# A change to a kernel

A Trainium2 kernel in raw Bass. Each change is traced through the code before it is run; then its result is given, and at the end why.

## The inputs

From the reference program:

~~~python
D_MODEL = 1024
BATCH = 1
SEQ = 512
DEPTH = 1
CHUNK = 64
EPS = 1e-6
ATTN_HEADS = 16
ATTN_KV_HEADS = 4
HEAD_DIM = 64
WINDOW = 128
WINDOW_CHUNKS = WINDOW // CHUNK
ROPE_THETA = 10000.0
Q_W = ATTN_HEADS * HEAD_DIM
KV_W = ATTN_KV_HEADS * HEAD_DIM
SSD_INNER = 2 * D_MODEL
SSD_HEAD_DIM = 64
SSD_HEADS = SSD_INNER // SSD_HEAD_DIM
SSD_GROUPS = 4
SSD_HPG = SSD_HEADS // SSD_GROUPS
SSD_STATE = 128
SSD_CONV = 4
BC_W = SSD_GROUPS * SSD_STATE
SSD_CONV_DIM = SSD_INNER + 2 * BC_W
D_FF = 2816
FFN_CONV = 3
IN_WIDTHS = (Q_W, KV_W, KV_W, SSD_INNER, SSD_CONV_DIM, SSD_HEADS, D_MODEL, D_MODEL)
D_IN = sum(IN_WIDTHS)
kernel_name = "hybrid_swa_sink_ssd_convffn_block"
_drawn_inputs = setup_inputs
def setup_inputs(seed: int = 0) -> dict:
    key = jax.random.key(seed)
    ks = jax.random.split(key, 24)
    nrm = lambda k, shape, scale: jax.random.normal(k, shape, jnp.float32) * scale
    gain = lambda k, n: 1.0 + nrm(k, (DEPTH, n), 0.05)
    dt0 = jnp.exp(jax.random.uniform(ks[6], (DEPTH, SSD_HEADS), jnp.float32,
                                     math.log(1e-3), math.log(1e-1)))
    offsets = jax.random.randint(ks[1], (BATCH, 1), 0, 4096, dtype=jnp.int32)
    return {
        "x": nrm(ks[0], (BATCH, SEQ, D_MODEL), 1.0),
        "positions": offsets + jnp.arange(SEQ, dtype=jnp.int32)[None, :],
        "mix_pre_norm": gain(ks[2], D_MODEL),
        "w_in": nrm(ks[3], (DEPTH, D_MODEL, D_IN), D_MODEL ** -0.5),
        "attn_sinks": nrm(ks[4], (DEPTH, ATTN_HEADS), 0.5),
        "ssd_conv_w": nrm(ks[5], (DEPTH, SSD_CONV, SSD_CONV_DIM), SSD_CONV ** -0.5),
        "ssd_conv_b": nrm(ks[7], (DEPTH, SSD_CONV_DIM), 0.02),
        "ssd_dt_bias": dt0 + jnp.log(-jnp.expm1(-dt0)),
        "ssd_a_log": jnp.log(jax.random.uniform(ks[8], (DEPTH, SSD_HEADS), jnp.float32, 1.0, 16.0)),
        "ssd_d": 1.0 + nrm(ks[9], (DEPTH, SSD_HEADS), 0.05),
        "ssd_norm": gain(ks[10], SSD_INNER),
        "w_attn_out": nrm(ks[11], (DEPTH, Q_W, D_MODEL), Q_W ** -0.5),
        "w_ssd_out": nrm(ks[12], (DEPTH, SSD_INNER, D_MODEL), SSD_INNER ** -0.5),
        "w_out": nrm(ks[13], (DEPTH, D_MODEL, D_MODEL), D_MODEL ** -0.5),
        "mix_post_norm": gain(ks[14], D_MODEL),
        "ffn_pre_norm": gain(ks[15], D_MODEL),
        "w_up": nrm(ks[16], (DEPTH, D_MODEL, 2 * D_FF), D_MODEL ** -0.5),
        "ffn_conv_w": nrm(ks[17], (DEPTH, FFN_CONV, 2 * D_FF), FFN_CONV ** -0.5),
        "ffn_conv_b": nrm(ks[18], (DEPTH, 2 * D_FF), 0.02),
        "w_down": nrm(ks[19], (DEPTH, D_FF, D_MODEL), D_FF ** -0.5),
        "ffn_post_norm": gain(ks[20], D_MODEL),
    }
def setup_inputs(seed=0):
    import zlib
    import numpy as np
    out = dict(_drawn_inputs(seed))
    spreads = {}
    factors = {'attn_sinks': 8.0, 'ffn_conv_b': 3.464}
    for name, (base, spread) in spreads.items():
        noise = np.random.default_rng([zlib.crc32(name.encode()), seed]).standard_normal(out[name].shape)
        drawn = base * np.exp(spread * noise) if base else spread * noise
        out[name] = __import__('jax').numpy.asarray(drawn.astype(out[name].dtype))
    for name, factor in factors.items():
        out[name] = (out[name] * factor).astype(out[name].dtype)
    return out
~~~

## The kernel

This version passes the check below. Parts that the changes do not touch are left out, as marked.

~~~python
from contextlib import ExitStack
import concourse.bass as bass
from concourse import mybir
F32 = mybir.dt.float32
F32R = mybir.dt.float32r
I32 = mybir.dt.int32
ALU = mybir.AluOpType
ACT = mybir.ActivationFunctionType
AX_X = mybir.AxisListType.X
P = 128
EPS = 1e-6
ROPE_THETA = 10000.0
# ... lines 13 to 16 left out
def hybrid_block(nc, x, positions, mix_pre_norm, w_in, attn_sinks, ssd_conv_w, ssd_conv_b, ssd_dt_bias,
                 ssd_a_log, ssd_d, ssd_norm, w_attn_out, w_ssd_out, w_out, mix_post_norm,
                 ffn_pre_norm, w_up, ffn_conv_w, ffn_conv_b, w_down, ffn_post_norm, out):
    S, D = x.shape[1], x.shape[2]
    NT, KD = S // P, D // P
    NG = 4
    HD, QH = 64, 4
    SH = 8
    QW, KW = QH * HD, HD
    XW = SH * HD
    BLK = 2048
    QKV = QW + 2 * KW
    NH = NG * SH
    QKV0 = QKV + NH
    HALF = HD // 2
    INNER, STATE_W = NG * XW, NG * P
# ... lines 33 to 41 left out
    FF = w_down.shape[1]
    KF = FF // P
    XT = (INNER + 2 * STATE_W) // P
    KI = INNER // P
# ... lines 46 to 48 left out
    PER_G = 7
    NR1 = KI + KD + 2 * KF + FTAPS * 2 * KF - P
    N_C1 = PER_G * NG
# ... lines 52 to 59 left out
    with ctx:
        def sb(name, shape, dt=F32, where=ctx):
            return where.enter_context(nc.sbuf_tensor(name, shape, dt))
        def sem(name):
            return ctx.enter_context(nc.semaphore(name))
# ... lines 65 to 69 left out
        oT = sb("oT", [P, KD, S])
        yT = sb("yT", [P, KI, S])
        ident = sb("ident", [P, P])
        par = sb("par", [P, 2, P])
# ... lines 74 to 78 left out
        gctx = ExitStack()
# ... lines 80 to 84 left out
        tri = sb("tri", [P, P], where=gctx)
        above_f = sb("above_f", [P, P], where=gctx)
        qkv_sb = sb("qkv_sb", [P, NT, QKV0], where=gctx)
        qk_rot = sb("qk_rot", [P, NT, QW + 2 * KW], where=gctx)
        rtmp = sb("rtmp", [P, QW + KW], where=gctx)
        va = sb("va", [P, NT + 1, HD], where=gctx)
# ... lines 91 to 94 left out
        conv = sb("conv", [P, 6, S], where=gctx)
        tanh_c = sb("tanh_c", [P, 2, S], where=gctx)
        x_tok = sb("x_tok", [P, NT, XW], where=gctx)
        decay_m = sb("decay_m", [P, SH, P], where=gctx)
        c_dec = sb("c_dec", [P, SH, P], where=gctx)
        sums_bc = sb("sums_bc", [P, SH, P], where=gctx)
        grow_bc = sb("grow_bc", [P, SH, P], where=gctx)
        probs = sb("probs", [P, QH, P], where=gctx)
# ... lines 103 to 109 stand in the diff
        dec = sb("dec", [P, 3, NT, NH], where=gctx)
# ... lines 111 to 116 stand in the diff
        prow = early[:, 0:3 * P].rearrange("p (a b) -> p a b", a=3)
        nrow = early[0:KD, 3 * P:4 * P]
        posi = early[0:NT, 4 * P:5 * P].bitcast(I32)
        inv = early[:, 5 * P:5 * P + HALF]
        gctx.close()
# ... lines 122 to 124 left out
        rhi = sb("rhi", [P, KF, S], F32R)
        rlo = sb("rlo", [P, KF, S], F32R)
        gt = sb("gt", [P, 2, S])
# ... lines 128 to 133 left out
        normw = oT[:, 0:4, :].rearrange("p a b -> p (a b)").rearrange("p (w d) -> p w d", w=2)
        ps = ctx.enter_context(nc.psum_tensor("ps", [P, 8, 512], F32))
        S_ = {}
        for name in (
            "x_in0", "x_in1", "x_in2", "x_in3", "consts_in", "par_in", "par2_in", "posT_ok", "pool_c", "loaded0", "loaded1", "hi_done", "lo_done", "blk_done",
            "band_zero", "dve_chain", "pool_chain", "xsq", "rstd", "xn", "xT_mm", "u_plain", "uhi_ok", "u_ok", "u2_ok", "parT_mm", "par_ok",
            "ang_ok", "rope_tab", "hp_ok",
# ... lines 141 to 147 stand in the diff
            "up_mm", "ftap", "fconv", "ftanh", "f_ok", "fhi_ok", "flo_ok", "fpar_ok", "dn_mm", "e_sq", "e_rstd", "e_ok", "stored",
        ):
# ... lines 150 to 154 left out
        def bank(b, n=512):
            return ps[:, b, 0:n]
        def plain(t):
            return two(work[:, 2 * t:2 * t + 2, :]).rearrange("p (k c) -> p k c", k=KD)
        def tile_done(eng, G, f):
            if f % 2 == 0:
                eng.wait_ge(s["conv_mm"], G * 3 + (f // 2 + 1))
# ... lines 162 to 167 stand in the diff
        def conv_col(G, f):
            return G + INNER // P if f == 0 else G + (INNER + STATE_W) // P if f == 1 else G * 4 + f - 2
        def group_heads(G):
            return slice(G * SH, (G + 1) * SH)
        def qkv_width(G):
            return QKV if G else QKV0
        def loaded_by(i, q, per=PER_G):
            return 64 * (i * per + q // 2 + 1)
        @block.sync
        def _(sp):
            def put(n, pieces):
                if n >= 2:
                    sp.wait_ge(s["lo_done"], n - 1)
# ... lines 181 to 189 left out
            def late_parameters():
# ... lines 191 to 195 left out
                at = 0
# ... lines 197 to 293 left out
        def _(pool):
            chain = [0]
            def link(ins):
                chain[0] += 1
                ins.then_inc(s["pool_chain"], 1)
                pool.wait_ge(s["pool_chain"], chain[0])
# ... lines 300 to 317 left out
            count = [HALF + 3]
# ... lines 319 to 347 left out
            pool.tensor_scalar(w0[:, NA:2 * NA], w1[:, NA:2 * NA], -1.0, 1.5707963267948966, ALU.mult, ALU.add).then_inc(s["ang_ok"], 1)
            def root_y(G):
# ... lines 350 to 352 left out
                pool.tensor_tensor(small[:, 20:24], small[:, 20:24], small[:, 0:1].to_broadcast([P, NT]), ALU.pow).then_inc(s["root_ok"], 1)
            def group(G):
                if G:
                    root_y(G - 1)
                view = lambda b: b[:, :].rearrange("p (h d) -> p h d", h=SH)
                for t in range(NT - 1):
                    T = G * NT + t
                    pool.wait_ge(s["decay_ok"], 1)
                    pool.wait_ge(s["st_mm"], G * (NT - 1) + t)
                    pool.wait_ge(s["xdt_ok"], T + 1)
                    pool.tensor_tensor(view(xdtd), view(xdt), dec[:, 0, t, group_heads(G)].unsqueeze(2).to_broadcast([P, SH, HD]),
# ... lines 364 to 370 stand in the diff
            for G in range(NG):
                group(G)
            root_y(NG - 1)
            for k in range(KD - 2):
                pool.wait_ge(s["mg_hi"], k + 1)
                pool.tensor_tensor(ulo[:, k, :], oT[:, k, :], uhi[:, k, :].bitcast(F32), ALU.subtract).then_inc(s["mg_lo"], 1)
# ... lines 377 to 393 left out
        def _(act):
            def hi(sl, landed, n_next, width=BLK, into=None):
                act.wait_ge(loaded[sl], landed)
                if n_next is not None:
                    act.wait_ge(s["blk_done"], n_next)
                act.activation(whi[sl][:, 0:width] if into is None else into, raw[sl][:, 0:width], ACT.Copy).then_inc(s["hi_done"], 1)
# ... lines 400 to 422 left out
            act.activation(fcw[:, :, :].rearrange("p k t -> p (k t)")[:, 0:P], ps[:, 3, NR1:NR1 + P], ACT.Copy).then_inc(s["par_ok"], 1)
# ... lines 424 to 430 left out
            for h in range(2):
                rows = slice(h * HD, (h + 1) * HD)
                act.activation(skip[rows, :], hp[rows, 2, :].rearrange("p (f a) -> p f a", a=2)[:, :, h], ACT.Copy).then_inc(s["hp_ok"], 1)
            def mean_y(G):
                act.wait_ge(s["norm_mm"], G + 1)
                act.wait_ge(s["root_ok"], G)
                act.activation(small[:, 16:20], ps[:, 7, 0:NT], ACT.Copy, scale=1.0 / XW).then_inc(s["mean_ok"], 1)
            def square_y(G):
# ... lines 439 to 444 stand in the diff
                    hi(q % 2, 64 * (q // 2 + 1), G * PER_G + j, width)
                def tap(f):
                    tile_done(act, G, f)
                    at = conv_col(G, f)
                    act.activation(conv[:, f, :], bank(4 + f % 4), ACT.Identity, scale=cw[:, TAPS - 1, at:at + 1],
                                   bias=cw[:, TAPS, at:at + 1]).then_inc(s["tapped"], 1)
                def tanh(f):
                    act.wait_ge(s["conv_ok"], G * 6 + (f + 1))
                    act.activation(tanh_c[:, f % 2, :], conv[:, f, :], ACT.Tanh).then_inc(s["tanhed"], 1)
                def tok(f):
                    act.wait_ge(s["tok_mm"], G * 5 + (f + 1))
                    if f == 0:
                        act.activation(b_tok[:, :], bank(TOK_BANK[0]), ACT.Copy).then_inc(s["tok_sb"], 1)
                    else:
                        act.activation(x_tok[:, :, (f - 1) * P:f * P], bank(TOK_BANK[f]).rearrange("p (t c) -> p t c", t=NT),
                                       ACT.Copy).then_inc(s["tok_sb"], 1)
                def gains(t, half):
                    T = G * NT + t
# ... lines 463 to 466 left out
                    for h in range(4 * half, 4 * half + 4):
                        at = G * SH + h
# ... lines 469 to 475 left out
                def skip_x(f):
                    act.wait_ge(s["hp_ok"], 3)
                    act.wait_ge(s["tok_mm"], G * 5 + f + 2)
                    act.activation(conv[:, 2 + f, :], conv[:, 2 + f, :], ACT.Copy,
                                   scale=skip[:, G * 4 + f:G * 4 + f + 1]).then_inc(s["skip_ok"], 1)
# ... lines 481 to 548 left out
                for t in range(NT):
                    T = G * NT + t
                    def softmax_exp():
                        act.wait_ge(s["smx"], T + 1)
                        act.wait_ge(s["pT_mm"], T)
# ... lines 554 to 557 left out
                    def tanh_gate(f):
                        if f % 2 == 0:
                            act.wait_ge(s["z_mm"], G * 2 + f // 2 + 1)
                        else:
                            act.wait_ge(s["blk_done"], G * PER_G + 6 + f // 2)
                        if f < 2:
                            act.wait_ge(s["silu_ok"], G * 6 + 5 + f)
                        else:
# ... lines 566 to 574 stand in the diff
                        for f in range(1, 4):
                            skip_x(f)
                    if t == 2:
# ... lines 578 to 583 stand in the diff
                    act.activation(pT[:, :, :].rearrange("p h l -> p (h l)"), bank(4), ACT.Copy).then_inc(s["pT_sb"], 1)
                    if t < NT - 1:
# ... lines 586 to 608 stand in the diff
                    else:
# ... lines 610 to 625 stand in the diff
                    n = i * 6 + (N_C2 + q)
                    hi((q + 1) % 2, 64 * (i * 3 + ((N_C2 + q + 1) // 2 + 1)), n)
                    if j == 0:
                        for m in range(2):
                            if m == 0:
                                act.wait_ge(s["gb_mm"], i * 2 + (r + 1))
                            else:
                                act.wait_ge(s["blk_done"], n + 1)
                            act.wait_ge(s["so_ok"], i * 4 + 2 * r)
                            act.activation(tga[m], bank(4 + m), ACT.Tanh, scale=0.5).then_inc(s["gb_tanh"], 1)
            act.wait_ge(s["blk_done"], N_D - 2)
            for k in range(KD):
                act.wait_ge(s["so_ok"], k + 1)
                act.activation(uhi[:, k, :], oT[:, k, :], ACT.Copy).then_inc(s["mg_hi"], 1)
# ... lines 640 to 659 left out
            def h_norm(t):
                act.wait_ge(s["h_rstd"], t + 1)
                act.activation(two(work[:, 2 * t:2 * t + 2, :]), resid[:, t, :], ACT.Copy,
                               scale=small[:, 36 + t:37 + t]).then_inc(s["hn_ok"], 1)
# ... lines 664 to 723 left out
        def _(dve):
            links = {"n": 0, "base": 0}
            def link(ins):
                links["n"] += 1
                ins.then_inc(s["dve_chain"], 1)
                dve.wait_ge(s["dve_chain"], links["base"] + links["n"])
            def lo(sl, done, width=BLK, h=None, into=None):
                dve.wait_ge(s["hi_done"], done)
                h = whi[sl][:, 0:width] if h is None else h
                dve.tensor_tensor(wlo[sl][:, 0:width] if into is None else into, raw[sl][:, 0:width], h.bitcast(F32),
                                  ALU.subtract).then_inc(s["lo_done"], 1)
            def heads(a, n, w):
                return a.unsqueeze(2).to_broadcast([P, n, w])
# ... lines 737 to 808 left out
            def gate_y(G):
                dve.wait_ge(s["zg_ok"], G * 4 + 4)
                dve.wait_ge(s["y_done"], G * NT + NT)
                for f in range(4):
                    y = yT[:, G * 4 + f, :]
                    dve.tensor_tensor(y, y, zg[:, f, :], ALU.mult).then_inc(s["gated"], 1)
            def sum_squares(G):
                dve.wait_ge(s["squared"], G * 4 + 4)
                for a, b in ((2, 3), (4, 5), (2, 4)):
                    ins = dve.tensor_tensor(conv[:, a, :], conv[:, a, :], conv[:, b, :], ALU.add)
                    if b != 4:
                        link(ins)
                    else:
                        ins.then_inc(s["sq_ok"], 1)
# ... lines 823 to 828 left out
                    dve.tensor_tensor(y, y, roots, ALU.mult).then_inc(s["yn_ok"], 1)
            def group(G):
                Q0 = PER_G * G
                sinkg = sinks[:, G * QH:(G + 1) * QH].rearrange("p (b a) -> p a b", a=2)
                def lo_next(j, width=BLK):
                    lo((Q0 + j + 1) % 2, G * PER_G + (j + 2), width)
                def taps(f):
                    dve.wait_ge(s["tapped"], G * 6 + (f + 1))
                    at = conv_col(G, f)
# ... lines 838 to 882 left out
                lo_next(4)
                taps(4)
                silu(3)
# ... lines 886 to 891 stand in the diff
                    c = slice(t * P, (t + 1) * P)
                    def gate(f):
                        dve.wait_ge(s["ztanh"], G * 4 + f + 1)
# ... lines 895 to 905 stand in the diff
                        sc = ps[:, 4:6, 0:2 * P].rearrange("p a (b k) -> p a b k", b=2)
                        mx = sm[:, 1, :].rearrange("p (a b) -> p a b", a=2)
                        if t == 0:
                            link(dve.memset(sc[0:64, :, :, 64:P], MASKED))
                        link(dve.tensor_reduce(sm[:, 0, :].rearrange("p (a b) -> p a b", a=2), sc, AX_X, ALU.max))
                        link(dve.tensor_tensor(mx, sm[:, 0, :].rearrange("p (a b) -> p a b", a=2), sinkg, ALU.max))
                        link(dve.tensor_scalar(sm[:, 2, :], sm[:, 1, :], -1.0, None, ALU.mult))
                        dve.tensor_tensor(sm[:, 3, :].rearrange("p (a b) -> p a b", a=2), sinkg, mx, ALU.subtract).then_inc(s["smx"], 1)
                    def divide():
                        dve.wait_ge(s["sexp"], (T + 1) * (QH + 1))
                        link(dve.tensor_tensor(sm[:, 2, :], sm[:, 0, :], sm[:, 3, :], ALU.add))
                        link(dve.reciprocal(sm[:, 3, :], sm[:, 2, :]))
                        dve.tensor_tensor(probs[:, :, :], probs[:, :, :], heads(sm[:, 3, :], QH, P), ALU.mult).then_inc(s["p_ok"], 1)
                    def times_dt():
                        dve.wait_ge(s["y_mm"], T)
# ... lines 921 to 995 stand in the diff
                for q in range(6):
                    r, j = divmod(q, 3)
                    n = i * 6 + (N_C2 + q)
                    lo((q + 1) % 2, n + 2)
                    if j == 2:
                        for m in range(2):
# ... lines 1002 to 1004 left out
                            else:
                                dve.wait_ge(s["blk_done"], n + 1)
# ... lines 1007 to 1009 left out
                            dve.tensor_tensor(o_, o_, gt[:, m:m + 1, :], ALU.add).then_inc(s["so_ok"], 1)
# ... lines 1011 to 1083 left out
            for t in range(NT - 1):
# ... lines 1085 to 1088 left out
                dve.scalar_tensor_tensor(out=wt, in0=wt, scalar=small[:, 48 + t:49 + t], in1=resid[:, t, :],
                                         op0=ALU.mult, op1=ALU.add).then_inc(s["e_ok"], 1)
            t = NT - 1
            for h in range(2):
                dve.wait_ge(s["e_sq"], NT + h)
                link(dve.tensor_tensor(work[:, 2 * t + h, :], bank(2 * t + h), normw[:, 1, 512 * h:512 * h + 512], ALU.mult))
            dve.wait_ge(s["e_rstd"], NT)
            for h in range(2):
                dve.scalar_tensor_tensor(out=work[:, 2 * t + h, :], in0=work[:, 2 * t + h, :], scalar=small[:, 48 + t:49 + t],
                                         in1=resid[:, t, 512 * h:512 * h + 512], op0=ALU.mult, op1=ALU.add).then_inc(s["e_ok"], 1)
        @block.tensor
# ... lines 1100 to 1113 stand in the diff
                pe.matmul(o, al, wh, start=False, stop=False)
                return pe.matmul(o, ah, wl, start=False, stop=last)
# ... lines 1116 to 1184 left out
            def products(G, t, weights, moving, first, last):
                for h in range(SH):
                    r = slice((h % 2) * HD, (h % 2 + 1) * HD)
                    ins = pe.matmul(ps[r, 2 + t % 2, (h // 2) * P:(h // 2 + 1) * P], weights[:, h * HD:(h + 1) * HD],
                                    moving[:, h, :], start=first if t == 0 else first and h < 2, stop=last if t == 0 else last and h >= SH - 2)
                return ins
            def diagonal(G, t):
                T = G * NT + t
                pe.wait_ge(s["m_ok"], T + 1)
                pe.wait_ge(s["xdt_ok"], T + 1)
                if t == 0:
                    pe.wait_ge(s["y_done"], max(T - 1, 0))
                    pe.wait_ge(s["tok_sb"], G * 5 + 1)
                products(G, t, xdt, decay_m, t == 0, True).then_inc(s["y_mm"], 1)
            def turn_p(G, t):
                pe.wait_ge(s["p_ok"], G * NT + t + 1)
                for h in range(QH):
                    ins = pe.transpose(ps[:, 4, h * P:(h + 1) * P], probs[:, h, :], ident[:, :])
                ins.then_inc(s["pT_mm"], 1)
            def weigh_values(G, t):
# ... lines 1205 to 1217 stand in the diff
                for t in range(NT):
                    ins = pe.matmul(ps[:, 7, t:t + 1], conv[:, 2, t * P:(t + 1) * P], ones[:, 0:1], start=True, stop=True)
                ins.then_inc(s["norm_mm"], 1)
            def group(G):
                Q0 = PER_G * G
                def block_ready(j):
                    pe.wait_ge(s["lo_done"], G * PER_G + (j + 1))
                    return (Q0 + j) % 2
                def before_tile(t):
# ... lines 1227 to 1230 left out
                    elif t == 2:
                        pe.wait_ge(s["y_done"], G * NT - 1)
                    else:
                        pe.wait_ge(s["y_done"], G * NT)
                for h in range(2):
# ... lines 1236 to 1238 left out
                    sl = block_ready(h)
                    wh, wl = (w[sl][:, 0:4 * qkv_width(G)].rearrange("p (k n) -> p k n", k=4) for w in (whi, wlo))
                    for t in range(NT):
# ... lines 1242 to 1245 left out
                        for k in range(4):
                            ins = tokens(bank(t, qkv_width(G)), uhi[:, 4 * h + k, c], ulo[:, 4 * h + k, c], wh[:, k, :], wl[:, k, :],
                                         h == 0 and k == 0, h == 1 and k == 3)
                        if t == NT - 1:
                            ins.then_inc(s["blk_done"], 1)
# ... lines 1251 to 1256 stand in the diff
                        elif h == 0 and t == 2:
                            weigh_values(G - 1, NT - 1)
                if G:
                    norm_sums(G - 1)
                def conv_tiles(j):
                    sl = block_ready(j)
# ... lines 1263 to 1273 stand in the diff
                            pe.wait_ge(s["conv_ok"], G * 6 + (f - 3))
                        features(4 + f % 4, sl, m, u).then_inc(s["conv_mm"] if m == 0 else s["blk_done"], 1)
                conv_tiles(2)
                pe.wait_ge(s["qkv_sb"], G * NT + NT)
# ... lines 1278 to 1289 left out
                def tok(f):
                    pe.wait_ge(s["silu_ok"], G * 6 + (1 if f == 0 else f + 2))
# ... lines 1292 to 1295 left out
                    elif f == 2:
                        pe.wait_ge(s["decay_ok"], 1)
# ... lines 1298 to 1304 stand in the diff
                def z_tile(f):
                    if f == 0:
                        pe.wait_ge(s["qkT_sb"], G * 3 + 1)
                    elif f == 1:
                        pe.wait_ge(s["tok_sb"], G * 5 + 2)
                    else:
                        pe.wait_ge(s["zg_ok"], G * 4 + f - 1)
                    sl = block_ready(5 + f // 2)
# ... lines 1313 to 1333 stand in the diff
                    for h in range(QH):
                        b, o = 4 + h % 2, (h // 2) * P
                        ins = pe.matmul(ps[:, b, o:o + P], qB[:, h, c], kB[:, c], start=True, stop=True)
                    ins.then_inc(s["s_mm"], 1)
                    if t == 0:
                        for f in range(2, 5):
# ... lines 1340 to 1362 stand in the diff
            def gate_a(i, first=False):
                n = i * 2 + N_C1
                if first:
                    pe.wait_ge(s["zg_ok"], NG * 4)
                pe.wait_ge(s["lo_done"], n + 1)
# ... lines 1368 to 1386 stand in the diff
            gate_a(0, True)
            with pe.Fori(1, NG) as i:
# ... lines 1389 to 1395 stand in the diff
                    r, j = divmod(q, 3)
                    pe.wait_ge(s["lo_done"], i * 6 + (N_C2 + q + 1))
                    if j == 0:
                        pe.wait_ge(s["gb_tanh"], i * 4 + 2 * r)
                        features(4, q % 2, 0, u).then_inc(s["gb_mm"], 1)
                        features(5, q % 2, 1, u).then_inc(s["blk_done"], 1)
                    elif j == 1:
                        pe.wait_ge(s["so_ok"], i * 4 + 2 * r)
                        y = lambda k: (rhi[:, k, :], rlo[:, k, :])
                        features(6, q % 2, 0, y, True, False)
                        features(7, q % 2, 1, y, True, False).then_inc(s["blk_done"], 1)
                    else:
                        pe.wait_ge(s["split_lo"], KD + KI)
                        y = lambda k: (rhi[:, KD + k, :], rlo[:, KD + k, :])
                        features(6, q % 2, 0, y, False, True).then_inc(s["so_mm"], 1)
                        features(7, q % 2, 1, y, False, True).then_inc(s["blk_done"], 1)
            def all_tokens(n, n0, acts_hi, acts_lo, tile_ok, bank_ok, done, between=lambda t, b: None):
                def part(b, k, t, halves=range(2)):
                    wh, wl = tiles(whi[b % 2][:, :], 2), tiles(wlo[b % 2][:, :], 2)
                    c = slice(t * P, (t + 1) * P)
# ... lines 1416 to 1422 left out
                def ready(b):
                    pe.wait_ge(s["lo_done"], n0 + b + 1)
# ... lines 1425 to 1463 left out
            half = slice(0, S // 2), slice(S // 2, S)
# ... lines 1465 to 1511 left out
~~~

## The check

Each version is built for the chip and then run in the instruction-level simulator with its race detector on. The run must end, and the outputs must be finite and agree with the reference within bounds. A version can fail by a data race, a semaphore race, a deadlock, NaN or inf, wrong values, a read of memory that it has not written, or a refusal by the build. The simulator fills memory that was never written with NaN and refuses most reads of bytes that still belong to an earlier tile. The race detector takes semaphore waits and drains, with what follows from them, as order. Queue order serves between TensorE's matmuls and transposes, except in the row-tile case below; on another engine it does not order a compute instruction's write after an earlier compute instruction's read, whatever the distance. It also counts as data races, when nothing orders them, two engines on one PSUM bank and 32-partition quadrant, reads included; two matmuls from different row tiles of one tiling mode into one bank and quadrant; and two Pool instructions in which different Q7 cores both read or both write the same 16 partitions, the cores being counted from each operand's start partition. A wait on an engine's compute instruction covers its earlier compute instructions. Most reads of SBUF or PSUM bytes last written under another tensor's name are refused, padding included.

## Change 1, to the kernel above

~~~diff
--- before.py
+++ after.py
@@ -103,7 +103,6 @@
         pT = sb("pT", [P, QH, P], where=gctx)
         zg = sb("zg", [P, 4, S], where=gctx)
         ones = sb("ones", [P, P], where=gctx)
-        cb_m = sb("cb_m", [P, P], where=gctx)
         sum_s = sb("sum_s", [P, NT, NH], where=gctx)
         adt = sb("adt", [P, NT * NH], where=gctx)
         dt_s = sb("dt_s", [P, NT, NH], where=gctx)
@@ -111,6 +110,7 @@
         state = sb("state", [P, XW], where=gctx)
         xdtd = sb("xdtd", [P, XW], where=gctx)
         sm = sb("sm", [P, 4, QH], where=gctx)
+        cb_m = qkv_sb[:, :, 0:P]
         dtw = decay_m[:, 0:6, :]
         sum_rows = decay_m[:, 6:8, :]
         early = zg[:, 0:2, :].rearrange("p a b -> p (a b)")
@@ -141,7 +141,7 @@
             "qkv_mm", "qkv_sb", "roped", "va_ok", "dtabs", "dtexp", "dt_ok", "decay_mm", "decay_ok",
             "qkT_mm", "qkT_sb", "conv_mm", "tapped", "conv_ok", "tanhed", "silu_ok", "tok_mm", "tok_sb",
             "rows_ok", "rows_out", "sums_in", "grow_in", "fell", "lexp", "grown", "skip_ok", "cb_mm", "cbm_ok", "s_mm", "smx", "sexp", "p_ok", "z_mm", "ztanh", "zg_ok",
-            "m_ok", "pT_mm", "pT_sb", "y_mm", "y_done", "xdt_ok", "xdtd_ok", "st_mm", "st_ok", "gated", "squared", "sq_ok",
+            "m_ok", "pT_mm", "pT_sb", "off_mm", "scaled", "y_mm", "y_done", "xdt_ok", "xdtd_ok", "st_mm", "st_ok", "gated", "squared", "sq_ok",
             "norm_mm", "mean_ok", "root_ok", "roots_out", "roots_in", "yn_ok", "o_mm", "o_sb",
             "split_hi", "split_lo", "ga_mm", "ga_tanh", "at_mm", "at_ok", "gb_mm", "gb_tanh", "so_mm", "so_ok",
             "mg_hi", "mg_lo", "mg_lo2", "res_in", "out_mm", "d_sq", "d_rstd", "d_h", "h_sq", "h_rstd", "hn_ok", "hT_mm", "h_plain", "h_hi", "h_ok",
@@ -162,6 +162,7 @@
             else:
                 eng.wait_ge(s["blk_done"], G * PER_G + (3 + f // 2))
         TOK_BANK = (2, 1, 3, 7, 6)
+        O_ORDER = (1, 2, 3, 4, 5, 0, 6, 7)
         cw = par[:, 0, 0:NCP].rearrange("p (k t) -> p k t", k=TAPS + 1)
         root_scr = nc.dram_tensor("roots_scratch", (NG, P, NT), F32).ap()
         sum_scr = nc.dram_tensor("sum_rows_scratch", (2, P, P), F32).ap()
@@ -364,7 +365,11 @@
                                        ALU.mult).then_inc(s["xdtd_ok"], 1)
                     pool.wait_ge(s["grow_in"], 16 * (G * (NT - 1) + t + 1))
                     pool.wait_ge(s["silu_ok"], G * 6 + 2)
-                    pool.wait_ge(s["y_mm"], T + 1 if t else T)
+                    if t:
+                        pool.wait_ge(s["scaled"], G * (NT - 2) + t)
+                    else:
+                        pool.wait_ge(s["y_mm"], T)
+                        pool.wait_ge(s["lo_done"], G * PER_G + 7)
                     pool.tensor_tensor(c_dec[:, :, :], grow_bc[:, :, :],
                                        conv[:, 1, (t + 1) * P:(t + 2) * P].unsqueeze(1).to_broadcast([P, SH, P]),
                                        ALU.mult).then_inc(s["grown"], 1)
@@ -439,6 +444,8 @@
                 for f in range(4):
                     act.wait_ge(s["gated"], G * 4 + f + 1)
                     act.activation(conv[:, 2 + f, :], yT[:, G * 4 + f, :], ACT.Square).then_inc(s["squared"], 1)
+            def split_o(k):
+                act.activation(rhi[:, KD + k, :], oT[:, k, :], ACT.Copy).then_inc(s["split_hi"], 1)
             def group(G):
                 def hi_next(j, width=BLK):
                     q = PER_G * G + j + 1
@@ -566,9 +573,9 @@
                             act.wait_ge(s["zg_ok"], G * 4 + f - 1)
                         act.activation(tanh_c[:, f % 2, :], bank(f % 2), ACT.Tanh, scale=0.5).then_inc(s["ztanh"], 1)
                     if t == 0:
+                        tanh_gate(0)
                         for f in range(2, 5):
                             tok(f)
-                        tanh_gate(0)
                     softmax_exp()
                     if t == 0:
                         hi_next(5)
@@ -578,6 +585,9 @@
                         hi_next(6, 4 * QKV if G < NG - 1 else BLK)
                     if t == NT - 1:
                         hi_next(7, 4 * QKV if G < NG - 1 else BLK)
+                        if G == NG - 1:
+                            for k in O_ORDER[0:5]:
+                                split_o(k)
                     else:
                         tanh_gate(t + 1)
                     act.wait_ge(s["pT_mm"], T + 1)
@@ -586,23 +596,19 @@
                         gains(t + 1, 0)
                     act.wait_ge(s["o_mm"], T + 1)
                     act.activation(oT[:, bass.ds(G * 2, 2), t * P:(t + 1) * P],
-                                   bank(4, 2 * P).rearrange("p (f c) -> p f c", f=2), ACT.Copy, scale=0.5).then_inc(s["o_sb"], 1)
+                                   bank(6, 2 * P).rearrange("p (f c) -> p f c", f=2), ACT.Copy, scale=0.5).then_inc(s["o_sb"], 1)
                     if t < NT - 1:
                         gains(t + 1, 1)
             for G in range(NG):
                 group(G)
             act.wait_ge(s["o_sb"], NG * NT)
-            for k in range(KD):
-                act.activation(rhi[:, KD + k, :], oT[:, k, :], ACT.Copy).then_inc(s["split_hi"], 1)
+            for k in O_ORDER[5:]:
+                split_o(k)
             SN = 0
-            act.wait_ge(s["yn_ok"], KD)
-            for k in range(KD):
+            def split_y(k):
                 act.activation(rhi[:, k, :], yT[:, k, :], ACT.Copy, scale=par[:, 1, SN + k:SN + k + 1]).then_inc(s["split_hi"], 1)
-            square_y(NG - 1)
-            def gate_a(i, first=False):
+            def gates_a(i):
                 n = i * 2 + N_C1
-                if not first:
-                    hi(1, 64 * (i + (N_C1 // 2 + 1)), n)
                 for m in range(2):
                     if m == 0:
                         act.wait_ge(s["ga_mm"], i + 1)
@@ -610,16 +616,27 @@
                         act.wait_ge(s["blk_done"], n + 1)
                     act.wait_ge(s["at_ok"], i * 2)
                     act.activation(tga[m], bank(m), ACT.Tanh, scale=0.5).then_inc(s["ga_tanh"], 1)
-                hi(0, 64 * (i + (N_C1 // 2 + 2)), n + 1)
-            gate_a(0, True)
+            def hi_gate(i):
+                hi(0, 64 * (i + (N_C1 // 2 + 2)), i * 2 + N_C1 + 1)
+            def hi_attention(i):
+                hi(1, 64 * (i + (N_C1 // 2 + 1)), i * 2 + N_C1)
+            hi_gate(0)
+            square_y(NG - 1)
+            gates_a(0)
+            act.wait_ge(s["yn_ok"], KD)
+            for k in range(KD):
+                split_y(k)
             mean_y(NG - 1)
-            with act.Fori(1, NG) as i:
-                gate_a(i)
+            for i in range(1, NG):
+                hi_attention(i)
+                gates_a(i)
+                hi_gate(i)
+                if i == 2:
+                    act.wait_ge(s["yn_ok"], KI)
+                    for k in range(KD, KI):
+                        split_y(k)
             act.wait_ge(s["at_ok"], 2 * NG)
             act.wait_ge(s["blk_done"], N_C2)
-            act.wait_ge(s["yn_ok"], KI)
-            for k in range(KD, KI):
-                act.activation(rhi[:, k, :], yT[:, k, :], ACT.Copy, scale=par[:, 1, SN + k:SN + k + 1]).then_inc(s["split_hi"], 1)
             with act.Fori(0, NG // 2) as i:
                 for q in range(6):
                     r, j = divmod(q, 3)
@@ -886,6 +903,9 @@
                 taps(5)
                 silu(4)
                 silu(5)
+                dve.wait_ge(s["cb_mm"], G + 1)
+                dve.tensor_tensor(cb_m, bank(6).rearrange("p (t l) -> p t l", t=NT), tri[:, :].unsqueeze(1).to_broadcast([P, NT, P]),
+                                  ALU.mult).then_inc(s["cbm_ok"], 1)
                 h8 = lambda b: b.rearrange("p (h d) -> p h d", h=SH)
                 for t in range(NT):
                     T = G * NT + t
@@ -895,11 +915,10 @@
                         dve.scalar_tensor_tensor(out=zg[:, f, :], in0=tanh_c[:, f % 2, :], scalar=1.0, in1=bank(f % 2),
                                                  op0=ALU.add, op1=ALU.mult).then_inc(s["zg_ok"], 1)
                     def masked_gains():
-                        dve.wait_ge(s["cbm_ok"], T + 1)
                         for q in range(2):
                             dve.wait_ge(s["lexp"], 2 * T + q + 1)
                             m = decay_m[:, 4 * q:4 * q + 4, :]
-                            ins = dve.tensor_tensor(m, m, cb_m[:, :].unsqueeze(1).to_broadcast([P, 4, P]), ALU.mult)
+                            ins = dve.tensor_tensor(m, m, cb_m[:, t:t + 1, :].to_broadcast([P, 4, P]), ALU.mult)
                         ins.then_inc(s["m_ok"], 1)
                     def maximum():
                         dve.wait_ge(s["s_mm"], T + 1)
@@ -921,75 +940,76 @@
                         if t == 0:
                             dve.wait_ge(s["tok_sb"], G * 5 + 5)
                         dve.tensor_tensor(h8(xdt[:, :]), h8(x_tok[:, t, :]), heads(dt_s[:, t, group_heads(G)], SH, HD), ALU.mult).then_inc(s["xdt_ok"], 1)
-                    def masked_cb():
-                        dve.wait_ge(s["cb_mm"], T + 1)
-                        dve.tensor_tensor(cb_m[:, :], bank(6, P), tri[:, :], ALU.mult).then_inc(s["cbm_ok"], 1)
-                    masked_cb()
+                    maximum()
                     if t == 0:
-                        masked_gains()
-                        maximum()
-                        times_dt()
+                        dve.wait_ge(s["cbm_ok"], G + 1)
+                    masked_gains()
+                    times_dt()
+                    divide()
+                    if t == 0:
                         gate(0)
-                        divide()
                         lo_next(5)
-                    else:
-                        maximum()
-                        masked_gains()
-                        times_dt()
-                        divide()
+                    if t == 2:
+                        lo_next(6, 4 * QKV if G < NG - 1 else BLK)
                     if t < NT - 1:
                         gate(t + 1)
-                    if t == 2:
-                        lo_next(6, 4 * QKV if G < NG - 1 else BLK)
-                    if t == NT - 1:
+                    else:
                         lo_next(7, 4 * QKV if G < NG - 1 else BLK)
+                    if 0 < t < NT - 1:
+                        dve.wait_ge(s["off_mm"], G * (NT - 1) + t)
+                        dve.tensor_tensor(h8(state[:, :]), h8(state[:, :]), heads(dec[:, 2, t, group_heads(G)], SH, HD),
+                                          ALU.mult).then_inc(s["scaled"], 1)
+                        dve.wait_ge(s["scaled"], G * (NT - 2) + t)
+                        dve.wait_ge(s["st_mm"], G * (NT - 1) + (t + 1))
+                        dve.tensor_tensor(state[:, :], state[:, :], bank(7), ALU.add).then_inc(s["st_ok"], 1)
                     dve.wait_ge(s["y_mm"], T + 1)
                     dve.wait_ge(s["skip_ok"], G * 4 + 4)
                     dve.tensor_tensor(yT[:, G * 4:G * 4 + 4, c], bank(2 + t % 2).rearrange("p (f c) -> p f c", f=4), conv[:, 2:6, c],
                                       ALU.add).then_inc(s["y_done"], 1)
-                    if t < NT - 1:
-                        dve.wait_ge(s["st_mm"], G * (NT - 1) + (t + 1))
-                        if t == 0:
-                            dve.tensor_copy(state[:, :], bank(7)).then_inc(s["st_ok"], 1)
-                        else:
-                            link(dve.tensor_tensor(h8(state[:, :]), h8(state[:, :]), heads(dec[:, 2, t, group_heads(G)], SH, HD), ALU.mult))
-                            dve.tensor_tensor(state[:, :], state[:, :], bank(7), ALU.add).then_inc(s["st_ok"], 1)
+                    if t == 0:
+                        dve.wait_ge(s["st_mm"], G * (NT - 1) + 1)
+                        dve.tensor_copy(state[:, :], bank(7)).then_inc(s["st_ok"], 1)
                 if G < NG - 1:
                     gate_y(G)
             for G in range(NG):
                 group(G)
-            for k in range(KD):
-                dve.wait_ge(s["split_hi"], k + 1)
+            def split_o(at):
+                k = O_ORDER[at]
+                dve.wait_ge(s["split_hi"], at + 1)
                 dve.tensor_tensor(rlo[:, KD + k, :], oT[:, k, :], rhi[:, KD + k, :].bitcast(F32), ALU.subtract).then_inc(s["split_lo"], 1)
-            def split_y(k, count):
-                dve.wait_ge(s["split_hi"], count)
+            def split_y(k):
+                dve.wait_ge(s["split_hi"], KD + k + 1)
                 dve.scalar_tensor_tensor(out=rlo[:, k, :], in0=yT[:, k, :], scalar=par[:, 1, k:k + 1],
                                          in1=rhi[:, k, :].bitcast(F32), op0=ALU.mult, op1=ALU.subtract).then_inc(s["split_lo"], 1)
-            gate_y(NG - 1)
-            for k in range(KD // 2):
-                split_y(k, KD + k + 1)
-            sum_squares(NG - 1)
-            def gate_a(i, first=False):
+            def gate_a(i):
                 n = i * 2 + N_C1
-                if not first:
+                if i:
                     lo(1, n + 2)
-                lo(0, n + 3)
+                    lo(0, n + 3)
                 for m in range(2):
                     dve.wait_ge(s["ga_tanh"], i * 2 + (m + 1))
                     if m == 0:
                         dve.wait_ge(s["at_mm"], i + 1)
                     else:
                         dve.wait_ge(s["blk_done"], n + 2)
-                    dve.scalar_tensor_tensor(out=oT[:, bass.ds(i * 2 + m, 1), :], in0=gt[:, m:m + 1, :], scalar=1.0,
+                    dve.scalar_tensor_tensor(out=oT[:, i * 2 + m:i * 2 + m + 1, :], in0=gt[:, m:m + 1, :], scalar=1.0,
                                              in1=ps[:, 2 + m:3 + m, :], op0=ALU.add, op1=ALU.mult).then_inc(s["at_ok"], 1)
-            gate_a(0, True)
+            for at in range(5):
+                split_o(at)
+            gate_y(NG - 1)
+            for at in range(5, KD):
+                split_o(at)
+            lo(0, N_C1 + 3)
+            sum_squares(NG - 1)
+            gate_a(0)
+            for k in range(KD):
+                split_y(k)
+            gate_a(1)
             normalize(NG - 1)
-            for k in range(KD // 2, KD):
-                split_y(k, KD + k + 1)
-            with dve.Fori(1, NG) as i:
-                gate_a(i)
+            gate_a(2)
             for k in range(KD, KI):
-                split_y(k, KD + k + 1)
+                split_y(k)
+            gate_a(3)
             before = links["n"]
             with dve.Fori(0, NG // 2) as i:
                 links["n"], links["base"] = 0, i * 4 + before
@@ -1100,14 +1120,14 @@
         def _(pe):
             def tiles(w, k):
                 return w.rearrange("p (k n) -> p k n", k=k)
-            def features(b, sl, m, acts, first=True, last=True, span=slice(0, S), split=None):
+            def features(b, sl, m, acts, first=True, last=True, span=slice(0, S), split=None, ks=tuple(range(KD))):
                 hi_, lo_ = (tiles(w, KD) for w in split or (whi[sl][:, :], wlo[sl][:, :]))
-                for k in range(KD):
+                for k in ks:
                     ah, al = acts(k)
                     c = slice(m * P, (m + 1) * P)
-                    pe.matmul(bank(b)[:, span], hi_[:, k, c], ah[:, span], start=first and k == 0, stop=False)
+                    pe.matmul(bank(b)[:, span], hi_[:, k, c], ah[:, span], start=first and k == ks[0], stop=False)
                     pe.matmul(bank(b)[:, span], hi_[:, k, c], al[:, span], start=False, stop=False)
-                    ins = pe.matmul(bank(b)[:, span], lo_[:, k, c], ah[:, span], start=False, stop=last and k == KD - 1)
+                    ins = pe.matmul(bank(b)[:, span], lo_[:, k, c], ah[:, span], start=False, stop=last and k == ks[-1])
                 return ins
             def tokens(o, ah, al, wh, wl, first, last):
                 pe.matmul(o, ah, wh, start=first, stop=False)
@@ -1205,13 +1225,26 @@
                 T = G * NT + t
                 pe.wait_ge(s["pT_sb"], T + 1)
                 pe.wait_ge(s["va_ok"], T * 2 + 2)
-                for h in range(QH):
-                    r = slice((h % 2) * 64, (h % 2) * 64 + 64)
-                    for half in (1, 0):
-                        o = ps[r, 4, (h // 2) * P + 64 * half:(h // 2) * P + 64 * half + 64]
-                        v = qkv_sb[:, t, QW + KW:QW + 2 * KW] if half else va[:, t, :]
-                        ins = pe.matmul(o, v, pT[:, (h % 2) * 2 + h // 2, 64 * half:64 * half + 64], start=True, stop=True)
+                if t:
+                    pe.wait_ge(s["o_sb"], T)
+                else:
+                    pe.wait_ge(s["tok_sb"], G * 5 + 5)
+                for half in (1, 0):
+                    cols = slice(64 * half, 64 * half + 64)
+                    v = qkv_sb[:, t, QW + KW:QW + 2 * KW] if half else va[:, t, :]
+                    for a in range(2):
+                        o = ps[64 * a:64 * a + 64, 6, 0:2 * P].rearrange("p (f c) -> p f c", f=2)[:, :, cols]
+                        ins = pe.matmul(o, v, pT[:, 2 * a:2 * a + 2, cols], start=True, stop=True)
                 ins.then_inc(s["o_mm"], 1)
+            def from_state(G, t):
+                T = G * NT + t
+                pe.wait_ge(s["st_ok"], G * (NT - 1) + t)
+                pe.wait_ge(s["grown"], G * (NT - 1) + t)
+                if T > 1:
+                    pe.wait_ge(s["y_done"], T - 1)
+                if t == 1:
+                    pe.wait_ge(s["tok_sb"], G * 5 + 3)
+                products(G, t, state, c_dec, True, False).then_inc(s["off_mm"], 1)
             def norm_sums(G):
                 pe.wait_ge(s["sq_ok"], G + 1)
                 pe.wait_ge(s["st_ok"], (G + 1) * (NT - 1))
@@ -1251,6 +1284,7 @@
                         elif h == 1:
                             ins.then_inc(s["qkv_mm"], 1)
                         if h == 0 and t == 0:
+                            from_state(G - 1, NT - 1)
                             diagonal(G - 1, NT - 1)
                         elif h == 0 and t == 1:
                             turn_p(G - 1, NT - 1)
@@ -1263,11 +1297,11 @@
                     for m in range(2):
                         f = 2 * (j - 2) + m
                         if f == 0:
-                            pe.wait_ge(s["o_sb"], G * NT)
+                            pe.wait_ge(s["pT_sb"], G * NT)
                         elif f == 1:
                             pe.wait_ge(s["sexp"], G * NT * (QH + 1))
                         elif f == 2:
-                            pe.wait_ge(s["cbm_ok"], G * NT)
+                            pe.wait_ge(s["o_sb"], G * NT)
                         elif f == 3:
                             pe.wait_ge(s["mean_ok"], G)
                         else:
@@ -1298,7 +1332,7 @@
                     elif f == 3:
                         pe.wait_ge(s["conv_ok"], G * 6 + 4)
                     else:
-                        pe.wait_ge(s["cbm_ok"], G * NT + 1)
+                        pe.wait_ge(s["cbm_ok"], G + 1)
                     for t in range(NT):
                         ins = pe.transpose(ps[:, TOK_BANK[f], t * P:(t + 1) * P], conv[:, f + (f > 0), t * P:(t + 1) * P], ident[:, :])
                     ins.then_inc(s["tok_mm"], 1)
@@ -1313,21 +1347,19 @@
                     features(f % 2, sl, f % 2, u).then_inc(s["z_mm"] if f % 2 == 0 else s["blk_done"], 1)
                 tok(0)
                 tok(1)
+                pe.wait_ge(s["silu_ok"], G * 6 + 2)
+                pe.wait_ge(s["conv_ok"], G * 6 + 3)
+                for t in range(NT):
+                    c = slice(t * P, (t + 1) * P)
+                    ins = pe.matmul(ps[:, 6, c], conv[:, 0, c], conv[:, 1, c], start=True, stop=True)
+                ins.then_inc(s["cb_mm"], 1)
+                z_tile(0)
                 for t in range(NT):
                     T = G * NT + t
                     c = slice(t * P, (t + 1) * P)
-                    pe.wait_ge(s["silu_ok"], G * 6 + 2)
-                    if t == 0:
-                        pe.wait_ge(s["conv_ok"], G * 6 + 3)
-                    else:
-                        pe.wait_ge(s["cbm_ok"], T)
-                        pe.wait_ge(s["tok_sb"], G * 5 + 5)
-                    pe.matmul(bank(6, P), conv[:, 0, c], conv[:, 1, c], start=True, stop=True).then_inc(s["cb_mm"], 1)
-                    if t == 0:
-                        z_tile(0)
                     pe.wait_ge(s["qkT_sb"], G * 3 + 3)
                     if t:
-                        pe.wait_ge(s["o_sb"], T)
+                        pe.wait_ge(s["pT_sb"], T)
                         pe.wait_ge(s["sexp"], T * (QH + 1))
                     else:
                         pe.wait_ge(s["conv_ok"], G * 6 + 6)
@@ -1340,23 +1372,16 @@
                             tok(f)
                     if t < NT - 1:
                         z_tile(t + 1)
-                        turn_p(G, t)
-                    if t:
-                        pe.wait_ge(s["st_ok"], G * (NT - 1) + t)
-                        pe.wait_ge(s["grown"], G * (NT - 1) + t)
-                        if T > 1:
-                            pe.wait_ge(s["y_done"], T - 1)
-                        if t == 1:
-                            pe.wait_ge(s["tok_sb"], G * 5 + 3)
-                        products(G, t, state, c_dec, True, False)
-                    if t < NT - 1:
-                        diagonal(G, t)
                         pe.wait_ge(s["xdtd_ok"], G * (NT - 1) + t + 1)
                         if t:
                             pe.wait_ge(s["st_ok"], G * (NT - 1) + t)
                         else:
                             pe.wait_ge(s["tok_sb"], G * 5 + 5)
                         pe.matmul(bank(7), b_tok[:, c], xdtd[:, :], start=True, stop=True).then_inc(s["st_mm"], 1)
+                        turn_p(G, t)
+                        if t:
+                            from_state(G, t)
+                        diagonal(G, t)
                         weigh_values(G, t)
             for G in range(NG):
                 group(G)
@@ -1368,19 +1393,21 @@
                 pe.wait_ge(s["ga_tanh"], i * 2)
                 features(0, 0, 0, u).then_inc(s["ga_mm"], 1)
                 if first:
+                    from_state(NG - 1, NT - 1)
                     diagonal(NG - 1, NT - 1)
                     turn_p(NG - 1, NT - 1)
+                features(1, 0, 1, u).then_inc(s["blk_done"], 1)
+                if first:
                     weigh_values(NG - 1, NT - 1)
-                features(1, 0, 1, u).then_inc(s["blk_done"], 1)
                 pe.wait_ge(s["lo_done"], n + 2)
                 pe.wait_ge(s["at_ok"], i * 2)
                 if first:
                     pe.wait_ge(s["y_done"], NG * NT)
                 def o(k):
                     if first:
-                        pe.wait_ge(s["split_lo"], k + 1)
+                        pe.wait_ge(s["split_lo"], O_ORDER.index(k) + 1)
                     return rhi[:, KD + k, :], rlo[:, KD + k, :]
-                features(2, 1, 0, o).then_inc(s["at_mm"], 1)
+                features(2, 1, 0, o, ks=O_ORDER).then_inc(s["at_mm"], 1)
                 features(3, 1, 1, o).then_inc(s["blk_done"], 1)
                 if first:
                     norm_sums(NG - 1)
@@ -1389,7 +1416,6 @@
                 gate_a(i)
             pe.wait_ge(s["o_sb"], NG * NT)
             pe.wait_ge(s["sexp"], NG * NT * (QH + 1))
-            pe.wait_ge(s["cbm_ok"], NG * NT)
             pe.wait_ge(s["mean_ok"], NG)
             with pe.Fori(0, NG // 2) as i:
                 for q in range(6):
~~~

### Trace

1. Hunks in the diff's order.
 - `cb_m` becomes `qkv_sb[:, :, 0:P]`, four tiles wide, instead of its own 512 bytes.
 - Semaphores `off_mm` and `scaled` are added, and `O_ORDER` is (1,2,3,4,5,0,6,7).
 - Pool: the wait before `c_dec` changes.
 - ACT: `tanh_gate(0)` goes ahead of `tok(2..4)`; five `split_o` run inside the last tile; `oT` is evacuated from bank 6. The tail is reordered: `Fori` is unrolled, and the `split_y(8..15)` loop moves to `i == 2`.
 - DVE: one `cb_m` multiply per group; tile order, state update and tail change.
 - PE: `features` takes `ks`; `weigh_values` writes bank 6; `from_state` is split out; the `cb` products fill bank 6; bank waits change.

2. `cb_m` over `qkv_sb`. Columns 0:128 hold q and v lies at 320:384, so v survives. Could the next group's evacuation overwrite `cb_m` before `masked_gains` of tile 3 reads it? In PE order, `diagonal(G-1, 3)` sits at h=0, t=0 and waits `m_ok` T+1. `qkv_mm` rises only at h=1, so evacuation behind `qkv_mm` is ordered. The rope's own reads are in omitted lines and are left open.

3. Bank 6. The `cb` products wait `conv_ok` G*6+3 and fill 4*128 = 512 columns. Each uses `start=True` with no accumulation, so the cleared bits do no harm. DVE reads after `cb_mm` G+1; `tok(4)` writes after `cbm_ok` G+1; `weigh_values` at t=0 waits `tok_sb` G*5+5, and later tiles wait `o_sb` T. Conv tile f=2 (bank 6) waits `o_sb` G*NT. Bank 6 has a closing wait at each handover.

4. `weigh_values` indexing. The old head h used rows 64*(h%2), block h//2 and `pT` index (h%2)*2+h//2. The new form with a=h%2, f=h//2 reads `pT[:, 2a:2a+2]`, so index 2a+f: the same product.

5. Bank 4. Scores at t>0 wait `pT_sb` T and `sexp` T*5. `turn_p` waits `p_ok`, which follows `sexp`. Conv f=0 waits `pT_sb` G*NT, which covers the last reader of bank 4.

6. State chain, G=0. Tile 0: the copy raises `st_ok` to 1. Tile 1: the state matmul and `from_state` both wait `st_ok` 1; `off_mm` becomes 1; DVE scales (`scaled` 1), waits on it, then adds (`st_ok` 2). Pool at t=1 waits `scaled` 0*2+1 before rewriting `c_dec`, so tile 1's read is over. Tile 2 repeats with `scaled` 2, `off_mm` 2, `st_ok` 3. Tile 3's `from_state` runs in the next group; Pool's next rewrite waits `y_mm` G*NT, which follows it on PE. The ordering holds.

7. Could the new order deadlock? At t=0, ACT's `tanh_gate(0)` needs `z_mm` and `silu_ok` G*6+5; both come before `tok(2..4)` on PE and DVE. Pool's `lo_done` G*7+7 is `lo_next(5)` in DVE tile 0, which needs no `c_dec`. `z_tile(2)` needs that same count. No cycle appears.

8. Early `split_o`. k=1..5 were written by groups 0..2, and conv f=2 of group 3 waited `o_sb` 12. DVE's matching count is `at + 1`, and PE uses `O_ORDER.index(k) + 1`. `rhi` and `rlo` reuse the bytes of the group buffers; whether rows 9..13 touch `va`, `probs` or `pT` still in use depends on omitted allocations.

9. Tail: which rows of `rhi` do the two splits use? KD = 1024/128 = 8 and KI = 2048/128 = 16. Attention goes to `rhi[:, KD + k, :]` for k=0..7, rows 8..15. `split_y(k)` writes `rhi[:, k, :]`, and the loop `range(KD, KI)` also writes rows 8..15. They are the same bytes.

10. Who still needs the attention rows? PE's `gate_a(i)` runs for i=0..3, and each runs `features(2, 1, 0, o, ks=O_ORDER)` and `features(3, 1, 1, o)` with `o(k)` returning `rhi[:, KD + k, :], rlo[:, KD + k, :]`. So i=2 and i=3 read rows 8..15. In the old code ACT wrote the second half of y only after `at_ok` 2*NG and `blk_done` N_C2; DVE wrote its low half after the loop over all gates.

11. What does the new write wait for? ACT at i=2 runs `hi_attention(2)` (`blk_done` 32), `gates_a(2)` (`ga_mm` 3, `blk_done` 33, `at_ok` 4) and `hi_gate(2)` (`blk_done` 33), then `yn_ok` 16, then writes rows 8..15. N_C1 = 28, so 33 is reached by `features(1, ...)` of gate 2; the attention products of gate 2 raise `at_mm` to 3 and `blk_done` to 34, and ACT waits for neither.

12. Could `yn_ok` 16 bring the missing order? It comes from `normalize(NG - 1)` on DVE, which stands before `gate_a(2)`, so it proves at most gate 1. The `at_ok` 2*NG wait now stands after the writes. Thus ACT overwrites `rhi` rows 8..15 with no order against PE's reads in gate 2, and none against gate 3.

13. DVE side: `split_y(8..15)` on `rlo` follows `gate_a(2)`, whose waits on `at_mm` 3 and `blk_done` 34 cover gate 2's reads. Gate 3 still reads `rlo` rows 8..15 afterwards: DVE's write stands before its `gate_a(3)`, and PE's `o(k)` waits on `split_lo` only when `first`. That is a second unordered pair; if the write lands first, the last two output tiles use y in place of attention.

14. Weighing. The group-loop changes close on their waits, with the byte reuse of step 8 undecidable. The tail does not close: on every schedule ACT's `rhi[:, 8..15]` writes are unordered with PE's reads in gates 2 and 3. Wrong numbers would follow too, but the unordered access is what the race detector should report first. The forecast is a data race.

Verdict before the run: it fails with a data race (chance of passing: 4 in 100).

### Result

The version failed with a data race.

~~~text
RaceCondition: Single-core race (core 0)
WRITE(rhi) without proper synchronization with prior op READ(rhi) which is PE instruction #2244, but this WRITE is only synchronized with PE instructions through #2226.
Prior Instruction I-6071 :  PE Matmult out=[dt.float32@ps_set+1024:[[4096, 128], [1, 512]]] in=[dt.float32r@rhi_set+4096:[[11264, 128], [1, 512]], dt.float32r@wlo1_set:[[2048, 128], [1, 128]]] start_tensor_calc=False stop_tensor_calc=False tile_size=(128, 128) tile_position=(0, 0) 
Current Instruction I-1679 : ACT Activation wait:S[yn_ok]>=16 out=[dt.float32r@rhi_set+4096:[[11264, 128], [1, 512]]] in=[dt.float32@yT_set+4096:[[8192, 128], [1, 512]], 0, dt.float32@par_set+136:[[256, 128], [1, 1]], 0] func=ActivationFunctionType.Copy  update:S[split_hi]++1
~~~

## Trying a fix

Step 11 found it, step 13 its DVE twin: I-1679 writes `rhi` at 4096, row 8, knowing PE through #2226, `features(1, ...)`. Read #2244, 18 matmuls later, is k=0 of `features(2, ...)`. Both second-half splits must follow gate 3's attention reads.

~~~diff
--- before.py
+++ after.py
@@ -632,10 +632,9 @@
                 gates_a(i)
                 hi_gate(i)
-                if i == 2:
-                    act.wait_ge(s["yn_ok"], KI)
-                    for k in range(KD, KI):
-                        split_y(k)
             act.wait_ge(s["at_ok"], 2 * NG)
             act.wait_ge(s["blk_done"], N_C2)
+            act.wait_ge(s["yn_ok"], KI)
+            for k in range(KD, KI):
+                split_y(k)
             with act.Fori(0, NG // 2) as i:
                 for q in range(6):
@@ -1008,7 +1007,7 @@
             normalize(NG - 1)
             gate_a(2)
+            gate_a(3)
             for k in range(KD, KI):
                 split_y(k)
-            gate_a(3)
             before = links["n"]
             with dve.Fori(0, NG // 2) as i:
~~~

`at_ok` 8 follows DVE's wait for `blk_done` 36, the last attention product of gate 3, so ACT's writes come after every read of rows 8 to 15. DVE's writes follow `gate_a(3)` likewise. The `split_hi` counts stay in order, and DVE's gate 3 needs nothing from the moved splits, so no cycle arises. All `split_lo` increments still precede the final loop. The remaining risk is a fault in the final loop or an omitted part, hidden by the early stop. Chance of passing: 88 in 100.

The patched version passed the check.

The pass confirms the order for both moved loops, in the simulator alone; the patched version was not run on a chip. The patch cures the fault by putting y's second-half splits back after gate 3 on both engines, where they stood before the change; the rest of the change stays.

Two corrections. "step 13 its DVE twin": DVE's writes were no race but came before gate 3's reads. "every read of rows 8 to 15" holds for the attention reads; the final loop reads y there later.

## Why change 1 failed

The deciding rule, from the check and the message: a write on ACT must be ordered after PE's earlier read of the same bytes, by semaphore waits or drains or what follows from them. Before the change, `at_ok` 2*NG and `blk_done` N_C2 stood ahead of ACT's writes, and DVE's stood after its gate loop.

A chip is harmed too: the Trainium skill's architecture page says engines order only through semaphores. By the code, gate 3 would even always read y (not run).

The trace in hindsight. The forecast was right, decided by steps 9 to 11.

Steps 12 to 14 err about gate 3: "none against gate 3", "a second unordered pair", "unordered with PE's reads in gates 2 and 3". ACT's `hi_attention(3)` follows its writes and feeds DVE's `lo(1, 36)`, which follows DVE's writes; PE waits `lo_done` 34+2 = 36 before gate 3's attention products. Both writes are therefore ordered first, and "if the write lands first" is always the case: certain wrong values (not run). The patched version lacks this second fault.

Steps 2 and 8 left doubts on omitted lines; the pass of the patched version settles them for the simulator.

To carry over. When a write is moved earlier into bytes that still hold another operand, list every read of the old contents in all loop trips, and check that the order left before the write, direct or through other engines' waits, covers the last such read; then check whether later waits force the write ahead of reads still to come.
